# Gate-block stores moved from the scalar queue to the sync queue in quarters, with the expert-unit schedule and the row-sum schedule shifted to match

A Trainium2 kernel in raw Bass, reviewed for correctness before it was run.

## The reference

~~~python
import math
import jax, jax.numpy as jnp
from jax import lax
import numpy as np
D_MODEL = 1024
BATCH = 1
SEQ = 512
DEPTH = 1
DEC_BATCH = 8
DEC_SEQ = 8
PAST_LEN = 4096
PAGE_SIZE = 128
N_META = 16
NORM_EPS = 1e-6
CONV_A_DIM = D_MODEL
CONV_A_W = 3
SSD_INNER = 2 * D_MODEL
SSD_HEADDIM = 64
SSD_HEADS = SSD_INNER // SSD_HEADDIM
SSD_STATE = 128
SSD_GROUPS = 4
SSD_HPG = SSD_HEADS // SSD_GROUPS
SSD_CONV_W = 4
SSD_CONV_DIM = SSD_INNER + 2 * SSD_GROUPS * SSD_STATE
SSD_CHUNK = 128
IN_DIM = 3 * CONV_A_DIM + SSD_INNER + SSD_CONV_DIM + SSD_HEADS + 2 * D_MODEL
PEER_HEADS = 8
N_KEYS = 128
N_EXPERTS = N_KEYS * N_KEYS
PEER_TOPK = 16
PEER_QDIM = 256
PEER_HALF = PEER_QDIM // 2
PEER_BLOCK = 256
kernel_name = 'hybrid_shortconv_ssd_peer_step'
def rmsnorm(x, w):
    xf = x.astype(jnp.float32)
    inv = lax.rsqrt(jnp.mean(xf * xf, axis=-1, keepdims=True) + NORM_EPS)
    return (xf * inv).astype(x.dtype) * w.astype(x.dtype)
def causal_dwconv(x_padded, w):
    c = x_padded.shape[-1]
    return lax.conv_general_dilated(
        x_padded, w.astype(x_padded.dtype)[:, None, :], window_strides=(1,), padding='VALID',
        dimension_numbers=('NWC', 'WIO', 'NWC'), feature_group_count=c)
def split_in_proj(proj):
    sizes = (CONV_A_DIM, CONV_A_DIM, CONV_A_DIM, SSD_INNER, SSD_CONV_DIM, SSD_HEADS, D_MODEL, D_MODEL)
    points = np.cumsum(np.array(sizes))[:-1].tolist()
    return jnp.split(proj, points, axis=-1)
def ssd_chunked(x, dt, a, bm, cm, state0, chunk):
    b, L = x.shape[0], x.shape[1]
    nc = L // chunk
    x = x.reshape(b, nc, chunk, SSD_GROUPS, SSD_HPG, SSD_HEADDIM)
    dt = dt.reshape(b, nc, chunk, SSD_GROUPS, SSD_HPG)
    bm = bm.reshape(b, nc, chunk, SSD_GROUPS, SSD_STATE)
    cm = cm.reshape(b, nc, chunk, SSD_GROUPS, SSD_STATE)
    cum = jnp.cumsum(dt * a, axis=2)
    causal = jnp.tril(jnp.ones((chunk, chunk), dtype=bool))[:, :, None, None]
    seg = cum[:, :, :, None] - cum[:, :, None, :]
    decay = jnp.exp(jnp.where(causal, seg, -jnp.inf))
    cb = jnp.einsum('bcqgn,bckgn->bcqkg', cm, bm)
    w_qk = cb[..., None] * decay * dt[:, :, None]
    y_diag = jnp.einsum('bcqkgh,bckghp->bcqghp', w_qk, x)
    decay_end = jnp.exp(cum[:, :, -1:] - cum)
    chunk_states = jnp.einsum('bckgn,bckgh,bckghp->bcghpn', bm, decay_end * dt, x)
    chunk_decay = jnp.exp(cum[:, :, -1])
    def step(s, inp):
        d, cs = inp
        return d[..., None, None] * s + cs, s
    final, prev = lax.scan(step, state0, (jnp.moveaxis(chunk_decay, 1, 0), jnp.moveaxis(chunk_states, 1, 0)))
    prev = jnp.moveaxis(prev, 0, 1)
    y_off = jnp.einsum('bcqgn,bcghpn,bcqgh->bcqghp', cm, prev, jnp.exp(cum))
    y = (y_diag + y_off).reshape(b, L, SSD_GROUPS, SSD_HPG, SSD_HEADDIM)
    return y, final
def token_mixers(h, conv_a_prev, conv_ssd_prev, ssm_prev, segments,
                 w_in, conv_a_w, w_a_out, ssd_conv_w, ssd_conv_b, ssd_dt_bias, ssd_a_log,
                 ssd_d, ssd_norm_w, w_ssd_out, w_o):
    b, L, _ = h.shape
    dty = h.dtype
    a_b, a_c, a_x, z, xbc, dt_raw, g_a, g_b = split_in_proj(h @ w_in)
    u = a_c * a_x
    u_full = jnp.concatenate([conv_a_prev.astype(dty), u], axis=1)
    br_a = (a_b * causal_dwconv(u_full, conv_a_w)) @ w_a_out
    new_conv_a = u_full[:, u_full.shape[1] - (CONV_A_W - 1):]
    xbc_full = jnp.concatenate([conv_ssd_prev.astype(dty), xbc], axis=1)
    xbc_c = jax.nn.silu(causal_dwconv(xbc_full, ssd_conv_w) + ssd_conv_b.astype(dty))
    new_conv_ssd = xbc_full[:, xbc_full.shape[1] - (SSD_CONV_W - 1):]
    xs, bm, cm = jnp.split(xbc_c, [SSD_INNER, SSD_INNER + SSD_GROUPS * SSD_STATE], axis=-1)
    xh = xs.astype(jnp.float32).reshape(b, L, SSD_GROUPS, SSD_HPG, SSD_HEADDIM)
    bm = bm.astype(jnp.float32).reshape(b, L, SSD_GROUPS, SSD_STATE)
    cm = cm.astype(jnp.float32).reshape(b, L, SSD_GROUPS, SSD_STATE)
    dt = jax.nn.softplus(dt_raw.astype(jnp.float32) + ssd_dt_bias.astype(jnp.float32))
    dt = dt.reshape(b, L, SSD_GROUPS, SSD_HPG)
    a = -jnp.exp(ssd_a_log.astype(jnp.float32)).reshape(SSD_GROUPS, SSD_HPG)
    state = ssm_prev.astype(jnp.float32).reshape(b, SSD_GROUPS, SSD_HPG, SSD_HEADDIM, SSD_STATE)
    ys = []
    start = 0
    for length, chunk in segments:
        y_seg, state = ssd_chunked(xh[:, start:start + length], dt[:, start:start + length], a,
                                   bm[:, start:start + length], cm[:, start:start + length], state, chunk)
        ys.append(y_seg)
        start += length
    y = jnp.concatenate(ys, axis=1) + ssd_d.astype(jnp.float32).reshape(SSD_GROUPS, SSD_HPG, 1) * xh
    gated = (y.reshape(b, L, SSD_INNER) * jax.nn.silu(z.astype(jnp.float32))).reshape(b, L, SSD_GROUPS, -1)
    gated = gated * lax.rsqrt(jnp.mean(gated * gated, axis=-1, keepdims=True) + NORM_EPS)
    yn = gated.reshape(b, L, SSD_INNER).astype(dty) * ssd_norm_w.astype(dty)
    br_b = yn @ w_ssd_out
    merged = jax.nn.sigmoid(g_a) * br_a + jax.nn.sigmoid(g_b) * br_b
    new_ssm = state.reshape(b, SSD_HEADS, SSD_HEADDIM, SSD_STATE).astype(ssm_prev.dtype)
    return merged @ w_o, new_conv_a, new_conv_ssd, new_ssm
def peer(h, w_q, sub_keys, u_tab, v_tab):
    b, L, d = h.shape
    t = h.reshape(-1, d)
    n_tok = t.shape[0]
    n_blk = -(-n_tok // PEER_BLOCK)
    tp = jnp.pad(t, ((0, n_blk * PEER_BLOCK - n_tok), (0, 0))).reshape(n_blk, PEER_BLOCK, d)
    def block(tb):
        q = (tb @ w_q).reshape(PEER_BLOCK, PEER_HEADS, 2, PEER_HALF)
        s = jnp.einsum('thik,hink->thin', q, sub_keys.astype(q.dtype)).astype(jnp.float32)
        s_top, i_top = lax.top_k(s, PEER_TOPK)
        cand = (s_top[:, :, 0, :, None] + s_top[:, :, 1, None, :]).reshape(PEER_BLOCK, PEER_HEADS, PEER_TOPK * PEER_TOPK)
        best_s, best_c = lax.top_k(cand, PEER_TOPK)
        i1 = jnp.take_along_axis(i_top[:, :, 0], best_c // PEER_TOPK, axis=-1)
        i2 = jnp.take_along_axis(i_top[:, :, 1], best_c % PEER_TOPK, axis=-1)
        eid = i1 * N_KEYS + i2
        g = jax.nn.softmax(best_s, axis=-1)
        act = jax.nn.gelu(jnp.einsum('thkd,td->thk', u_tab[eid], tb).astype(jnp.float32), approximate=False)
        return jnp.einsum('thk,thkd->td', (g * act).astype(tb.dtype), v_tab[eid])
    out = lax.map(block, tp).reshape(-1, d)[:n_tok]
    return out.reshape(b, L, d)
def layer(x, conv_a_prev, conv_ssd_prev, ssm_prev, segments, lw):
    (norm_mix_w, w_in, conv_a_w, w_a_out, ssd_conv_w, ssd_conv_b, ssd_dt_bias, ssd_a_log, ssd_d,
     ssd_norm_w, w_ssd_out, w_o, norm_ffn_w, peer_w_q, peer_sub_keys, peer_u, peer_v) = lw
    mix, ca, cs, ss = token_mixers(rmsnorm(x, norm_mix_w), conv_a_prev, conv_ssd_prev, ssm_prev, segments,
                                   w_in, conv_a_w, w_a_out, ssd_conv_w, ssd_conv_b, ssd_dt_bias,
                                   ssd_a_log, ssd_d, ssd_norm_w, w_ssd_out, w_o)
    x = x + mix
    x = x + peer(rmsnorm(x, norm_ffn_w), peer_w_q, peer_sub_keys, peer_u, peer_v)
    return x, ca, cs, ss
def setup_inputs(seed: int = 0) -> dict:
    key = jax.random.key(seed)
    ks = jax.random.split(key, 32)
    f32 = jnp.float32
    nrm = lambda k, shape, scale: jax.random.normal(k, shape, f32) * scale
    dt_init = jnp.exp(jax.random.uniform(ks[10], (DEPTH, SSD_HEADS), f32, math.log(1e-3), math.log(1e-1)))
    return {
        'x_prompt': nrm(ks[0], (BATCH, SEQ, D_MODEL), 1.0),
        'x_sample': nrm(ks[1], (DEC_BATCH, DEC_SEQ, D_MODEL), 1.0),
        'state_conv_a': nrm(ks[2], (DEPTH, DEC_BATCH, CONV_A_W - 1, CONV_A_DIM), 1.0),
        'state_conv_ssd': nrm(ks[3], (DEPTH, DEC_BATCH, SSD_CONV_W - 1, SSD_CONV_DIM), 1.0),
        'state_ssm': nrm(ks[4], (DEPTH, DEC_BATCH, SSD_HEADS, SSD_HEADDIM, SSD_STATE), 0.1),
        'meta_tokens': nrm(ks[5], (N_META, D_MODEL), 1.0),
        'norm_mix_w': 1.0 + nrm(ks[6], (DEPTH, D_MODEL), 0.02),
        'w_in': nrm(ks[7], (DEPTH, D_MODEL, IN_DIM), D_MODEL ** -0.5),
        'conv_a_w': nrm(ks[8], (DEPTH, CONV_A_W, CONV_A_DIM), CONV_A_W ** -0.5),
        'w_a_out': nrm(ks[9], (DEPTH, CONV_A_DIM, D_MODEL), CONV_A_DIM ** -0.5),
        'ssd_conv_w': nrm(ks[11], (DEPTH, SSD_CONV_W, SSD_CONV_DIM), SSD_CONV_W ** -0.5),
        'ssd_conv_b': nrm(ks[12], (DEPTH, SSD_CONV_DIM), 0.01),
        'ssd_dt_bias': dt_init + jnp.log(-jnp.expm1(-dt_init)),
        'ssd_a_log': jnp.log(jax.random.uniform(ks[13], (DEPTH, SSD_HEADS), f32, 1.0, 16.0)),
        'ssd_d': 1.0 + nrm(ks[14], (DEPTH, SSD_HEADS), 0.1),
        'ssd_norm_w': 1.0 + nrm(ks[15], (DEPTH, SSD_INNER), 0.02),
        'w_ssd_out': nrm(ks[16], (DEPTH, SSD_INNER, D_MODEL), SSD_INNER ** -0.5),
        'w_o': nrm(ks[17], (DEPTH, D_MODEL, D_MODEL), D_MODEL ** -0.5),
        'norm_ffn_w': 1.0 + nrm(ks[18], (DEPTH, D_MODEL), 0.02),
        'peer_w_q': nrm(ks[19], (DEPTH, D_MODEL, PEER_HEADS * PEER_QDIM), D_MODEL ** -0.5),
        'peer_sub_keys': nrm(ks[20], (DEPTH, PEER_HEADS, 2, N_KEYS, PEER_HALF), PEER_HALF ** -0.5),
        'peer_u': nrm(ks[21], (DEPTH, N_EXPERTS, D_MODEL), D_MODEL ** -0.5),
        'peer_v': nrm(ks[22], (DEPTH, N_EXPERTS, D_MODEL), PEER_HEADS ** -0.5),
        'norm_final_w': 1.0 + nrm(ks[23], (D_MODEL,), 0.02),
    }
def reference(x_prompt, x_sample, state_conv_a, state_conv_ssd, state_ssm, meta_tokens,
              norm_mix_w, w_in, conv_a_w, w_a_out, ssd_conv_w, ssd_conv_b, ssd_dt_bias, ssd_a_log,
              ssd_d, ssd_norm_w, w_ssd_out, w_o, norm_ffn_w, peer_w_q, peer_sub_keys, peer_u, peer_v,
              norm_final_w):
    bp, s_len = x_prompt.shape[0], x_prompt.shape[1]
    bs, ds_len = x_sample.shape[0], x_sample.shape[1]
    dty = x_prompt.dtype
    meta = jnp.broadcast_to(meta_tokens.astype(dty)[None], (bp, N_META, D_MODEL))
    xp = jnp.concatenate([meta, x_prompt], axis=1)
    xs = x_sample
    seg_prompt = ((N_META, N_META), (s_len, SSD_CHUNK))
    seg_sample = ((ds_len, ds_len),)
    ca_p, cs_p, ss_p, ca_s, cs_s, ss_s = [], [], [], [], [], []
    for l in range(DEPTH):
        lw = (norm_mix_w[l], w_in[l], conv_a_w[l], w_a_out[l], ssd_conv_w[l], ssd_conv_b[l],
              ssd_dt_bias[l], ssd_a_log[l], ssd_d[l], ssd_norm_w[l], w_ssd_out[l], w_o[l],
              norm_ffn_w[l], peer_w_q[l], peer_sub_keys[l], peer_u[l], peer_v[l])
        zero_ca = jnp.zeros((bp, CONV_A_W - 1, CONV_A_DIM), dty)
        zero_cs = jnp.zeros((bp, SSD_CONV_W - 1, SSD_CONV_DIM), dty)
        zero_ss = jnp.zeros((bp, SSD_HEADS, SSD_HEADDIM, SSD_STATE), jnp.float32)
        xp, a1, a2, a3 = layer(xp, zero_ca, zero_cs, zero_ss, seg_prompt, lw)
        xs, b1, b2, b3 = layer(xs, state_conv_a[l], state_conv_ssd[l], state_ssm[l], seg_sample, lw)
        ca_p.append(a1); cs_p.append(a2); ss_p.append(a3)
        ca_s.append(b1); cs_s.append(b2); ss_s.append(b3)
    y_prompt = rmsnorm(xp[:, N_META:], norm_final_w)
    y_sample = rmsnorm(xs, norm_final_w)
    return (y_prompt, y_sample, jnp.stack(ca_p), jnp.stack(cs_p), jnp.stack(ss_p),
            jnp.stack(ca_s), jnp.stack(cs_s), jnp.stack(ss_s))
_drawn_inputs = setup_inputs
def setup_inputs(seed=0):
    import zlib
    import numpy as np
    out = dict(_drawn_inputs(seed))
    spreads = {}
    factors = {'ssd_conv_b': 3.666, 'ssd_norm_w': 8.775, 'norm_final_w': 24.361, 'norm_ffn_w': 12.853}
    for name, (base, spread) in spreads.items():
        noise = np.random.default_rng([zlib.crc32(name.encode()), seed]).standard_normal(out[name].shape)
        drawn = base * np.exp(spread * noise) if base else spread * noise
        out[name] = __import__('jax').numpy.asarray(drawn.astype(out[name].dtype))
    for name, factor in factors.items():
        out[name] = (out[name] * factor).astype(out[name].dtype)
    return out
~~~

## The kernel before

This version passed the check below.

Parts that the change does not touch are left out, as marked.

~~~python
from contextlib import ExitStack
import concourse.bass as bass
from concourse import mybir
ALU = mybir.AluOpType
ACT = mybir.ActivationFunctionType
AX = mybir.AxisListType
F32 = mybir.dt.float32
F32R = mybir.dt.float32r
BF16 = mybir.dt.bfloat16
U32 = mybir.dt.uint32
P = 128
D = 1024
KT = D // P
N_META, SEQ = 16, 512
DEC_B, DEC_L = 8, 8
TP = N_META + SEQ
TS = DEC_B * DEC_L
T = TP + TS
HF = T // 2
HP = TP - HF
TK = T - N_META
HK = TK // 2
EPS = 1e-6
HEADS, HEADDIM, STATE = 32, 64, 128
GROUPS, HPG = 4, 8
GW = HPG * HEADDIM
XT = 2 * D // P
CT = XT + 2 * GROUPS
HA, HS = 2, 3
LA = HA + TP + DEC_B * (HA + DEC_L)
LS = HS + TP + DEC_B * (HS + DEC_L)
CHUNKS = [(0, N_META)] + [(N_META + P * c, P) for c in range(SEQ // P)] + [(TP, TS)]
NC = len(CHUNKS)
PH, NKEYS, TOPK = 8, 128, 16
NS = P
ND = TK - NS
HALF = P // 2
TT = [(ND, PH)] + [(t, PH) for t in range(0, ND - HALF, P)] + [(ND - HALF, PH // 2)]
TB = 16
TW_ = TB // 2
NB = ND // TB
SB = 2 * TB
GI = 8
NG = NKEYS // GI
LOWEST = -3.0e38
NT = 8
NQ = T // NT
UT = [13, 17, 17, 17, 9]
M_TILE = [sum(UT[:j]) for j in range(len(UT) + 1)]
M_TOP = M_TILE[-1]
M_LEAD = M_TOP + 2
UB = [2 - ((b + 1) * 11 // NB - b * 11 // NB) for b in range(NB)]
M_BLOCK = [M_LEAD + sum(UB[:b]) for b in range(NB + 1)]
M_GATE = M_BLOCK[-1]
HS_ = 4
UG = 6
N_PICK = PH * TOPK
DOTS_T = [0, 16, 16, 16, 7]
DOTS_B = [2 + (b % 4 == 3) for b in range(NB)]
D_TAIL = sum(DOTS_T) + sum(DOTS_B)
TAIL = NKEYS - GI
assert M_GATE == TAIL
SEARCH = 6 * 2 * PH * (NKEYS + 192) + 6 * PH * (TOPK * TOPK + 192) + 2304 + 2 * 6400
N_DT, N_XBC, N_A, N_Z, N_GB, N_GA, N_AO, N_SO, N_WO, N_WQ = 1, CT, 3 * KT, XT, KT, KT, KT, 2 * KT, KT, 2 * KT
N_PARK = N_A + N_Z + N_GB
N_PRE = 4
N_RAW = 5
WARM = 20
Q_RAW = 4
XR = -(-T // P)
U_DT = 0
U_PRE = U_DT + N_DT
U_XBC = U_PRE + N_PRE
U_PARK = U_XBC + N_XBC
U_GA = U_PARK + N_PARK - N_PRE
U_AO = U_GA + N_GA
U_SO = U_AO + N_AO
U_WO = U_SO + N_SO
U_WQ = U_WO + N_WO
U_PEER = U_WQ + N_WQ
UNITS = U_PEER + 2 * NKEYS
PARKED = [*range(U_PRE, U_XBC), *range(U_PARK, U_GA)]
L_WO = U_SO + KT
L_SHIFT = U_WO - L_WO
TURN0 = 4
RAW = 4
STORED = [b for q in range(2) for a in range(2) for b in range(4 * a + 2 * q, 4 * a + 2 * q + 2)]
COLS = dict(mix=0, ffn=8, fin=16, ca=24, cs=48, cb=144, sn=168, dd=184)
NCOLS = 200
def dots_of(b):
    d0 = sum(DOTS_T) + sum(DOTS_B[:b])
    return range(d0, d0 + DOTS_B[b])
def tail_dots(u):
    n = N_PICK - D_TAIL
    return range(D_TAIL + u * n // GI, D_TAIL + (u + 1) * n // GI)
def sums_of(i):
    return range((i - GI) * N_PICK // TAIL, (i - GI + 1) * N_PICK // TAIL)
def rows_in_order():
    use = [(k, M_TILE[j] + (i + 1) * UT[j] // (n + 1))
           for j, n in enumerate(DOTS_T) for i, k in enumerate(range(sum(DOTS_T[:j]), sum(DOTS_T[:j + 1])))]
    use += [(k, M_BLOCK[b] + UB[b]) for b in range(NB) for k in dots_of(b)]
    use += [(k, TAIL + 1 + u) for u in range(GI) for k in tail_dots(u)]
    return use + [(N_PICK + k, TAIL + i) for i in range(GI, NKEYS) for k in sums_of(i)]
ROWS = rows_in_order()
PLACE = {k: j for j, (k, _) in enumerate(ROWS)}
def gathers_after(m):
    if m == UT[0] + 1:
        return range(UG)
    return [j + UG for j, (_, c) in enumerate(ROWS) if max(c + 2, UT[0] + 2) == m and j + UG < len(ROWS)]
def trunk(nc, xT, x_rows, units, keys, cols, heads, hist_a, hist_s, ssm_in, rows_u, rows_v,
          yT, new_a, new_s, ssm_p, ssm_s):
    gate_dram = nc.dram_tensor("gate_scratch", [2 * NG, P, NB // 2, GI // 2 * SB], F32).ap()
    spill = nc.dram_tensor("parked_tiles", [N_PARK, P, T], F32).ap()
    act_dram = nc.dram_tensor("activation_scratch", [TAIL, P, ND], F32).ap()
    base = ((nc.sbuf_base + 63) // 64) * 64
    end = nc.sbuf_usable_end
    with ExitStack() as ctx:
        def at(name, off, shape, dt=F32):
            n = 4
            for s in shape[1:]:
                n *= s
            assert base + off + n <= end, (name, off + n, end - base)
            return nc.alloc_sbuf_tensor_at(name, shape, dt, offset=base + off)
        def sem(name):
            return ctx.enter_context(nc.semaphore(name))
        TW = 4 * T
        LSB, LAB = ((4 * w + 31) // 32 * 32 for w in (LS, LA))
        def stack(start):
            pos = [start]
            def put(name, shape, dt=F32):
                n = 4
                for s in shape[1:]:
                    n *= s
                r = at(name, pos[0], shape, dt)
                pos[0] += (n + 31) // 32 * 32
                return r
            return put, pos
        const, pos = stack(0)
        ident = const("ident", [P, P])
# ... lines 140 to 150 left out
        A_HIST = pos[0]
# ... lines 152 to 155 left out
        R_HT = pos[0]
        R_RING = R_HT + 2 * KT * TW
        R_XS = R_RING + (RAW + 4) * 4 * D
        R1 = R_XS + XT * TW
        R_TMP = R1 + 2 * KT * TW
        R_X = R_TMP + 18400
        R_MA = R_X + KT * TW
# ... lines 163 to 167 left out
        g_lo = at("g_lo", R_HT + KT * TW, [P, KT, TK], F32R)
        raw = at("raw", R_RING, [P, RAW, D])
        w_hi = at("w_hi", R_RING + RAW * 4 * D, [P, 2, D], F32R)
        w_lo = at("w_lo", R_RING + (RAW + 2) * 4 * D, [P, 2, D], F32R)
        x = at("x", R_X, [P, KT, T])
        xs = at("xs", R_XS, [P, XT, T])
# ... lines 174 to 185 left out
        R_C = R1 + 2 * GROUPS * TW
# ... lines 187 to 193 left out
        NE = NC - 1 + DEC_B
# ... lines 195 to 199 left out
        rows.append(at("rows_last", spos[0] + 4 * TW + 3 * 640, [P, D]))
        assert spos[0] + 4 * TW + 3 * 640 + 4 * D <= R_X
        prev = scr("prev", [P, 3, DEC_B // 2, GW])
        wT = scr("wT", [P, HPG, P])
# ... lines 204 to 227 left out
        tk, tpos = stack(R1)
        sc = tk("sc", [P, 2 * PH, NKEYS])
        eq = at("eq", tpos[0], [P, PH, TOPK * TOPK], BF16)
        cand = tk("cand", [P, PH, TOPK * TOPK])
        key_sb = tk("key_sb", [P, 2 * PH, NKEYS])
        top = tk("top", [P, 2 * PH, TOPK])
        topi = tk("topi", [P, 2 * PH, TOPK], U32)
# ... lines 235 to 242 left out
        R_UG = R1 + 2 * 4 * NKEYS * SB
        assert max(tpos[0], R1 + 2 * GI * ND * 4) <= R_UG and R_UG + (UG - 1) * 4 * D <= R_X
        late, lpos = stack(A_HIST)
        e_hi0 = late("e_hi0", [P, D], F32R)
        pick0 = late("pick0", [P, N_PICK])
        dots = late("dots", [P, N_PICK])
        coef = late("coef", [P, N_PICK])
        assert lpos[0] <= R_HT
        mid, mpos = stack(R_MA)
        pickT = mid("pickT", [P, 3, ND])
        ge = [mid(f"ge{i}", [P, ND]) for i in range(2)]
        e_hi1 = mid("e_hi1", [P, D], F32R)
        eid = mid("eid", [P, N_PICK], U32)
        ug = [at(f"ug{i}", R_UG + i * 4 * D, [P, D]) for i in range(UG - 1)] + [mid(f"ug{UG - 1}", [P, D])]
        g_sum = at("g_sum", R_UG, [P, KT, NS])
# ... lines 258 to 260 left out
        oh_2 = at("oh_2", R_XS + 8 * TB * P, [P, 2, TB, P])
        gt = at("gt", R1, [P, 2, NKEYS, SB])
        p_hi = [at("p_hi0", R1, [P, GI, ND], F32R), at("p_hi1", R_HT, [P, GI, ND], F32R)]
        p_lo = [at("p_lo0", R1 + 4 * GI * ND, [P, GI, ND], F32R),
                at("p_lo1", R_HT + 4 * GI * ND, [P, GI, ND], F32R)]
        abuf = at("abuf", R_XS, [P, 2, GI // 2, ND])
        gbuf = at("gbuf", R_XS + 4 * GI * ND, [P, 2, NB // 2, GI // 2, SB])
        yo = at("yo", R_XS, [P, KT, TK])
        ps = ctx.enter_context(nc.psum_tensor("ps", [P, 8, 512], F32))
# ... lines 270 to 283 left out
        pair_banks = [ps[:, 6:8, :], ps[:, 4:6, :]]
        ld = [sem(f"unit_loaded{i}") for i in range(RAW)]
        s_wbeg = sem("split_begun")
        s_whi = sem("weights_hi")
        s_w = sem("weights_split")
        s_unit = sem("unit_used")
        s_accf = [sem("acc0_read"), sem("acc1_read")]
# ... lines 291 to 371 left out
        s_gm = sem("gates_built")
        s_gt = sem("gates_copied")
        s_gs = sem("gates_stored")
        s_gl = [sem("gates_loaded0"), sem("gates_loaded1")]
        s_al = [sem("activations_loaded0"), sem("activations_loaded1")]
# ... lines 377 to 394 left out
        s_out = sem("states_stored")
        block = ctx.enter_context(nc.Block())
        def halves(a):
            return a.rearrange("p (a t) -> p a t", a=2)
        def squares_of(i):
            return sqg[i % 4][:] if i < XT else sq[i % 2][:, 0:TK]
        def kept(a):
            return a[:, N_META:]
        def pieces(a, line, h):
            tail = line[:, h + TP:].rearrange("p (b r) -> p b r", b=DEC_B)
            return [(a[:, 0, :], line[:, h:h + HF]), (a[:, 1, 0:HP], line[:, h + HF:h + TP]),
                    (a[:, 1, HP:HF].rearrange("p (b r) -> p b r", b=DEC_B), tail[:, :, h:])]
        def sample_view(a):
            return a.rearrange("p (b r) -> p b r", b=DEC_B)
        def line_out(cv, h):
            return sample_view(cv[:, h + TP:])[:, :, 0:DEC_L]
        def normed_rows(r, k, n):
            return halves(hf[k % 2][:, 0:n]) if k % 2 else ps[:, 4:6, 0:n // 2]
        def cxb_of(i):
            return 2 if i == 0 else (i - 1) % 2
        def c_(name, i):
            return col[:, COLS[name] + i:COLS[name] + i + 1]
        @block.sync
        def _(sp_):
            sp_.dma_start(col[:], cols).then_inc(s_col, 16)
            sp_.dma_start(raw[:, 0, :], units[0]).then_inc(ld[0], 16)
            for i in range(4):
                sp_.dma_start(x[:, 2 * i:2 * i + 2], xT[:, 2 * i:2 * i + 2]).then_inc(s_x[i], 16)
            sp_.dma_start(raw[:, 1, :], units[1]).then_inc(ld[1], 16)
            for i in range(XR):
                sp_.dma_start(rows[i][:], x_rows[:, i]).then_inc(s_xt[i], 16)
            sp_.dma_start(raw[:, 2, :], units[2]).then_inc(ld[2], 16)
            sp_.dma_start(hd[:, 0:2], heads).then_inc(s_in, 16)
            sp_.dma_start(raw[:, 3, :], units[3]).then_inc(ld[3], 16)
            sp_.dma_start(hista[:], hist_a).then_inc(s_in, 16)
            sp_.dma_start(hists[:], hist_s).then_inc(s_in, 16)
            def stream(n, r):
                sp_.wait_ge(s_w, n - RAW + 1)
                sp_.dma_start(raw[:, r, :], units[bass.ds(n, 1)].rearrange("a p k -> (a p) k")).then_inc(ld[r], 16)
            with sp_.Fori(1, UNITS // RAW) as i:
                for r in range(RAW):
                    stream(i * RAW + r, r)
            for n in range(UNITS // RAW * RAW, UNITS):
                sp_.wait_ge(s_w, n - RAW + 1)
                sp_.dma_start(raw[:, n % RAW, :], units[n]).then_inc(ld[n % RAW], 16)
        @block.gpsimd
        def _(pool):
            chain = [0]
            def link(ins):
                chain[0] += 1
                ins.then_inc(s_pc, 1)
                pool.wait_ge(s_pc, chain[0])
            pool.memset(ones, 1.0)
            pool.memset(ident[:], 0.0)
            pool.memset(causal[:], 1.0)
            pool.memset(smask[:], 1.0)
            pool.iota(iota_i[:], [[1, P]], base=0, channel_multiplier=0)
            link(pool.memset(rowmask[:], 1.0))
            pool.affine_select(out=ident[:], in_=ident[:], compare_op=ALU.not_equal, fill=1.0, base=0,
                               pattern=[[-1, P]], channel_multiplier=1)
            pool.affine_select(out=causal[:], in_=causal[:], compare_op=ALU.is_ge, fill=0.0, base=0,
                               pattern=[[1, P]], channel_multiplier=-1)
            pool.affine_select(out=smask[:], in_=smask[:], compare_op=ALU.is_ge, fill=0.0, base=0,
                               pattern=[[DEC_L, DEC_B], [1, DEC_L]], channel_multiplier=-1)
            link(pool.affine_select(out=rowmask[:], in_=rowmask[:], compare_op=ALU.is_ge, fill=0.0, base=0,
                                    pattern=[[-DEC_L, DEC_B]], channel_multiplier=1))
            pool.affine_select(out=smask[:], in_=smask[:], compare_op=ALU.is_ge, fill=0.0, base=0,
                               pattern=[[-DEC_L, DEC_B], [0, DEC_L]], channel_multiplier=1)
            pool.tensor_copy(iota[:], iota_i[:])
            pool.affine_select(out=rowmask[:], in_=rowmask[:], compare_op=ALU.is_ge, fill=0.0,
                               base=DEC_L - 1, pattern=[[DEC_L, DEC_B]], channel_multiplier=-1)\
                .then_inc(s_c, 1)
            def split_unit(r, s, landed, used, hi_done):
                pool.wait_ge(ld[r], landed)
                if used is not None:
                    pool.wait_ge(s_unit, used)
                pool.sem_inc(s_wbeg, 1)
                pool.tensor_scalar(w_hi[:, s, :], raw[:, r, :], 1.0, 1.0, ALU.mult, ALU.mult).then_inc(s_whi, 1)
                pool.wait_ge(s_whi, hi_done)
                pool.tensor_tensor(w_lo[:, s, :], raw[:, r, :], w_hi[:, s, :].bitcast(F32), ALU.subtract)\
                    .then_inc(s_w, 1)
            for n in range(RAW):
                split_unit(n, n % 2, 16, n - 1 if n >= 2 else None, n + 1)
            with pool.Fori(1, U_PEER // RAW) as i:
                for r in range(RAW):
                    split_unit(r, r % 2, i * 16 + 16, i * RAW + r - 1, i * RAW + r + 1)
            for n in range(U_PEER // RAW * RAW, U_PEER):
                split_unit(n % RAW, n % 2, 16 * (n // RAW + 1), n - 1, n + 1)
            def gather(j):
                if j >= UG:
                    pool.wait_ge(s_ud, j - UG + 1)
                k = ROWS[j][0]
                table, k = (rows_u, k) if k < N_PICK else (rows_v, k - N_PICK)
                pool.indirect_dma_start(
                    out=ug[j % UG][:], out_offset=None, in_=table,
                    in_offset=bass.IndirectOffsetOnAxis(ap=eid[:, k:k + 1], axis=0)).then_inc(s_ug[j % UG], 16)
            for m in range(2 * NKEYS):
                n = U_PEER + m
                pool.wait_ge(s_ehi, m + 1)
                pool.wait_ge(s_unit, n - 1)
                pool.tensor_tensor(w_lo[:, n % 2, :], raw[:, n % RAW, :], e_hi[m % HS_].bitcast(F32), ALU.subtract)\
                    .then_inc(s_w, 1)
                if m == UT[0] + 1:
                    pool.wait_ge(s_eid, 1)
# ... lines 499 to 501 left out
        def _(pe):
# ... lines 503 to 518 left out
            def part(n, k0, k1, mov=(h_hi, h_lo), L=None):
                L = n if L is None else L
                if k0 == 0:
                    if L >= 2:
                        pe.wait_ge(s_accf[L % 2], L // 2)
                    pe.wait_ge(s_w, n + 1)
                unit(n, L, *mov, ks=(k0, k1))
            def tile(n, L, mov_hi, mov_lo, units_=1):
                if L >= 2:
                    pe.wait_ge(s_accf[L % 2], L // 2)
                for u in range(units_):
                    pe.wait_ge(s_w, n + u + 1)
                    unit(n + u, L, mov_hi, mov_lo, u * KT, u == 0, u == units_ - 1)
            def square_sum(i, first, last_one):
# ... lines 533 to 556 left out
            def first_tile(n, L, mov, ready):
                units_ = mov[0].shape[1] // KT
                for k in range(KT * units_):
# ... lines 560 to 563 left out
                    if k1 == 0:
                        pe.wait_ge(s_w, n + u + 1)
                    unit(n + u, L, *mov, u * KT, u == 0, u == units_ - 1, ks=(k1, k1 + 1))
            def as_ready(n, L, mov, ready, count):
# ... lines 568 to 600 left out
            for c, (t0, n) in enumerate(CHUNKS):
                sample = c == NC - 1
                for g in range(GROUPS):
                    s = c * GROUPS + g
                    ch = slice(t0, t0 + n)
                    Bg, Cg = bc[:, g, ch], bc[:, GROUPS + g, ch]
                    ys = s - GROUPS
# ... lines 608 to 663 left out
                    if sample:
                        for q_ in range(4):
# ... lines 666 to 669 left out
                            for a in range(2):
                                half = slice(a * n // 2, (a + 1) * n // 2)
                                last = mm(pair_banks[q_ % 2][:, a, :], bTm[half, 4 * a + q_, :], xde[half, :],
                                          start=True, stop=True)
# ... lines 674 to 724 left out
            pe.wait_ge(s_key, 16)
            L0 = U_PEER - L_SHIFT
            def expert_unit(m, c, half, mov, t0, parts=None):
                par = (L0 + c) % 2
                pe.wait_ge(s_w, U_PEER + 1 + m)
                pe.wait_ge(s_accf[par], half)
                hi, lo = e_hi[c], w_lo[:, (U_PEER + c) % 2, :]
                for k in range(KT):
                    if parts:
# ... lines 734 to 754 left out
            for j in range(len(TT)):
# ... lines 756 to 762 left out
                if j:
                    if j + 1 < len(TT):
                        pe.wait_ge(s_scs, j + 2)
                    pe.wait_ge(s_pk, j + 1)
                    parts = [slice(0, P)] if TT[j][1] == PH else [slice(0, HALF), slice(HALF, P)]
                    for i in range(3):
                        for p_ in parts:
# ... lines 770 to 772 left out
            def gates(b, par, first):
                pe.wait_ge(s_oh, b + 1)
                pe.wait_ge(s_ow, b + 1)
                if not first:
                    pe.wait_ge(s_gt, b)
                for j in range(TB):
                    last = mm(ps[:, 4 + j // 4, j % 4 * P:(j % 4 + 1) * P], oh_g[:, par, j, :], oh_2[:, par, j, :],
                              start=True, stop=True)
                last.then_inc(s_gm, 1)
            for m in range(M_TOP, M_LEAD):
                activations(m)
            pe.wait_ge(s_pks, len(TT) - 1)
            for b in range(NB):
                gates(b, b % 2, b == 0)
                for m in range(M_BLOCK[b], M_BLOCK[b + 1]):
                    activations(m)
            for m in range(M_GATE, NKEYS):
                activations(m)
            def outputs(g, par):
                with pe.Fori(0, KT // HS_) as j:
                    pe.wait_ge(s_p, g * GI + GI)
                    for c in range(HS_):
                        expert_unit(g * KT + j * HS_ + (NKEYS + c), c, g * (KT // 2) + j * 2 + (L0 + NKEYS + c) // 2,
                                    (p_hi[par], p_lo[par]), 0)
            for u in range(KT):
                m = NKEYS + u
                expert_unit(m, m % HS_, (L0 + m) // 2, (p_hi[0], p_lo[0]), 0, s_p if u == 0 else None)
            outputs(1, 1)
            with pe.Fori(1, NG // 2 - 1) as i:
                for par in range(2):
                    outputs(i * 2 + par, par)
            outputs(NG - 2, 0)
            pe.wait_ge(s_osb, 1)
            for k in range(KT):
                last = pe.transpose(turned_rows[:, k], osb[:, k * P:(k + 1) * P], ident[:])
            last.then_inc(s_ot, 1)
            outputs(NG - 1, 1)
            added_squares(2 + GROUPS)
            spread_out(2 + GROUPS)
        @block.scalar
        def _(act):
# ... lines 814 to 999 left out
            def group_squares(g):
# ... lines 1001 to 1005 left out
                else:
                    i0 = 4 * (g - 2)
                    b0 = N_A + N_Z + i0
                    act.dma_start(sgb[:, i0:i0 + 4, :], spill[b0:b0 + 4, :, 0:TK].rearrange("a p t -> p a t"))\
                        .then_inc(s_gbl[g - 2], 16)
            act.wait_ge(s_unit, U_AO)
# ... lines 1012 to 1030 left out
            def query_copy(j, out):
                L = U_WQ - L_SHIFT + j
                act.wait_ge(s_unit, U_WQ + j + 1)
                return act.activation(halves(out), acck[L % 2], ACT.Copy)
            def unscaled_query(j):
                query_copy(j, qu[:, j, :]).then_inc(s_qu, 1)
# ... lines 1037 to 1048 left out
            def expert_hi(m, i=None, quads=1):
                n = U_PEER + m
                step = 0 if i is None else i * (4 * quads)
                act.wait_ge(ld[n % RAW], 16 * (n // RAW + 1) + (step * 4 if i is not None else 0))
                act.wait_ge(s_unit, n - HS_ + 1 + step)
                act.activation(e_hi[m % HS_], raw[:, n % RAW, :], ACT.Copy).then_inc(s_ehi, 1)
            for j in range(Q_RAW, N_WQ):
                link(query_copy(j, q[:, j, :]))
# ... lines 1057 to 1061 left out
                if j >= N_WQ - HS_:
                    expert_hi(j - (N_WQ - HS_))
            L0 = U_PEER - L_SHIFT
            def gelu(m, half, b, first=False):
                par = (L0 + b) % 2
                if not first and m < TAIL:
                    act.wait_ge(s_as[b], half * 16)
                act.wait_ge(s_unit, U_PEER + 1 + m)
                if m >= TAIL:
                    u = m - TAIL
                    act.activation(abuf[:, u // 4, u % 4, :], accp[par], ACT.Gelu).then_inc(s_accf[par], 1)
                    return
                act.activation(ge[b][:], accp[par], ACT.Gelu).then_inc(s_accf[par], 1)
                act.wait_ge(s_accf[par], (L0 + b) // 2 + 1 + half)
                act.dma_start(act_dram[bass.ds(m, 1)].rearrange("a p t -> (a p) t"), ge[b][:])\
                    .then_inc(s_as[b], 16)
            def activated(m):
                gelu(m, m // 2, m % 2, m < 2)
                expert_hi(m + HS_)
            def scores_out(j):
                nb = TT[j][1] // 2
                act.wait_ge(s_sc, j + 1)
                if j:
                    act.wait_ge(s_scf, j)
                act.activation(sc[:, 0:4 * nb].rearrange("p (a b) k -> p a (b k)", a=nb), ps[:, 4:4 + nb, :],
                               ACT.Copy).then_inc(s_scs, 1)
            scores_out(0)
            for j in range(len(TT)):
                m0, n = M_TILE[j], UT[j]
                heads = TT[j][1]
                for m in range(m0, m0 + n):
                    if m == m0 + n // 2 and j + 1 < len(TT):
                        scores_out(j + 1)
                    if m == m0 + 3 * n // 4 + 1:
                        act.wait_ge(s_be, j + 1)
                        act.activation(best[:, 0:heads], best[:, 0:heads], ACT.Exp).then_inc(s_bx, 1)
                    activated(m)
                if j:
                    act.wait_ge(s_pkT, j)
                    n = P if heads == PH else HALF
                    act.activation(pickT[:, :, TT[j][0]:TT[j][0] + n],
                                   S0[:, 0:3 * P].rearrange("p (a t) -> p a t", a=3)[:, :, 0:n],
                                   ACT.Copy).then_inc(s_pks, 1)
            def gates_out(b):
                B, part_ = b // 2, b % 2
                act.wait_ge(s_gm, b + 1)
                if B >= 2 and part_ == 0:
                    act.wait_ge(s_gs, 16 * (B - 1))
                act.activation(gt[:, B % 2, :, part_ * TB:(part_ + 1) * TB],
                               ps[:, 4:8, :].rearrange("p a (t i) -> p i (a t)", i=P),
                               ACT.Copy).then_inc(s_gt, 1)
                if part_:
                    act.wait_ge(s_gt, b + 1)
                    act.dma_start(gate_dram[:, :, B].rearrange("g p a -> p g a"),
                                  gt[:, B % 2].rearrange("p (g i) t -> p g (i t)", g=2 * NG)).then_inc(s_gs, 16)
            def weigh(b):
                act.wait_ge(s_eq, b + 1)
                for j in range(TW_, TB):
                    oh = oh_g[:, b % 2, j, :]
                    t = b * TB + j
                    last = act.activation(oh, oh, ACT.Copy, scale=pickT[:, 2, t:t + 1])
                last.then_inc(s_ow, 1)
            activated(M_TOP)
            act.wait_ge(s_pks, len(TT) - 1)
            weigh(0)
            activated(M_TOP + 1)
            for b in range(NB):
                gates_out(b)
                if b + 1 < NB:
                    weigh(b + 1)
                for m in range(M_BLOCK[b], M_BLOCK[b + 1]):
                    activated(m)
            def load_acts(g, hb):
                act.dma_start(abuf[:, hb], act_dram[bass.ds((g - 1) * GI + hb * (GI // 2), GI // 2)]
                              .rearrange("m p t -> p m t")).then_inc(s_al[hb], 16)
            def load_gates(g, hb):
                act.dma_start(gbuf[:, hb].rearrange("p b i t -> p b (i t)"),
                              gate_dram[bass.ds(g * 2 + hb, 1)].rearrange("a p b i -> (a p) b i"))\
                    .then_inc(s_gl[hb], 16)
            def load_half(g, hb):
                load_acts(g, hb)
                load_gates(g, hb)
            def hi_part(g, u, par):
                act.wait_ge(s_pm, g * GI + u + 1)
                act.activation(p_hi[par][:, u, :], abuf[:, u // 4, u % 4, :], ACT.Copy).then_inc(s_phi, 1)
            for u in range(GI):
                activated(TAIL + u)
                if u < 2:
                    act.wait_ge(s_gs, 16 * (NB // 2))
                    load_gates(0, u)
                hi_part(0, u, 0)
                if u == 5:
                    act.wait_ge(s_as[0], 8 * TAIL)
                    act.wait_ge(s_as[1], 8 * TAIL)
                    act.wait_ge(s_p, GI // 2)
                    load_half(1, 0)
            act.wait_ge(s_ud, N_PICK)
            act.activation(dots[:], dots[:], ACT.Gelu).then_inc(s_act, 1)
            act.wait_ge(s_p, GI)
            load_half(1, 1)
            def group(g, par, load, i=None):
                g0 = par if i is not None else g
                for u in range(GI):
                    hi_part(g, u, par)
                    expert_hi(NKEYS + (g0 - 1) * GI + u + HS_, i, 4)
                    if load and u % 4 == 3:
                        act.wait_ge(s_p, g * GI + u + 1)
                        load_half(g + 1, u // 4)
            group(1, 1, True)
            with act.Fori(1, NG // 2 - 1) as i:
                group(i * 2, 0, True, i)
                group(i * 2 + 1, 1, True, i)
            group(NG - 2, 0, True)
            group(NG - 1, 1, False)
            act.wait_ge(s_ud, 2 * N_PICK)
            act.activation(osb[:].rearrange("p (a t) -> p a t", a=2), acc_rows, ACT.Copy).then_inc(s_osb, 1)
            for m in range(2 * NKEYS - HS_, 2 * NKEYS):
                expert_hi(m)
            act.wait_ge(s_xs, 1)
            for k in range(KT):
                act.wait_ge(s_x2, GI * (NG - 1) + k + 1)
                square(KT + XT + k, kept(x[:, k, :]))
            deviation(2 + GROUPS)
            for k in range(KT):
                act.wait_ge(s_yo, k + 1)
                act.dma_start(yT[:, k], yo[:, k, :]).then_inc(s_yd, 16)
            act.wait_ge(s_out, 48)
            act.wait_ge(s_yd, 16 * KT)
        @block.vector
        def _(dve):
# ... lines 1192 to 1205 left out
            def diagonals(nq, n, i):
                return tt_(spread[0:nq, 0:n * nq].rearrange("p (a b) -> p a b", a=n),
                           ident[0:nq, 0:nq].unsqueeze(1).to_broadcast([nq, n, nq]),
                           i.unsqueeze(2).to_broadcast([nq, n, nq]), ALU.mult)
# ... lines 1210 to 1225 left out
            def normed(r, w, out_lo, out_hi, beside=None):
                n = out_lo.shape[2]
                for k in range(KT + 1):
# ... lines 1229 to 1239 left out
                    if beside:
                        beside(k)
            def unscaled_lo(i0, w, k, hi, lo):
                dve.wait_ge(s_uhi, i0 + k + 1)
                stt(lo[:, k, :], x[:, k, T - lo.shape[2]:], c_(w, k), hi[:, k, :].bitcast(F32), ALU.mult, ALU.subtract)\
                    .then_inc(s_u, 1)
# ... lines 1246 to 1266 left out
            def scale_parked(k):
                b = {0: 0, 4: 1, 7: 2}.get(k)
                if b is None:
                    return
                scale_stage(b)
            def scale_stage(b):
# ... lines 1273 to 1292 left out
            for i in range(4):
                part_ = slice(HEADS * i, HEADS * (i + 1))
                last = stt(dq[32:64, i * wq:(i + 1) * wq], pk[0][part_, :], 0.0, pkp[1][part_, :], ALU.max, ALU.add)
            link(last)
            link(ts_(sp[1][:], dq[32:64, :], hd[0:HEADS, 2:3], -1.0, ALU.mult, ALU.mult))
# ... lines 1298 to 1321 left out
            for j in range(CT):
                line, cv = line_s[j % 2], cv_s[j % 2]
                W = LS - HS
# ... lines 1325 to 1340 left out
            for c, (t0, n) in enumerate(CHUNKS):
                sample = c == NC - 1
                mask = smask[:].rearrange("p b r -> p (b r)") if sample else causal[0:n, 0:n]
                for g in range(GROUPS):
                    s = c * GROUPS + g
                    hs = slice(g * HPG, (g + 1) * HPG)
                    def per_head(i, w, n=n):
                        return dqT[0:n, c, i * 32 + g * HPG:i * 32 + (g + 1) * HPG].unsqueeze(2)\
                            .to_broadcast([n, HPG, w])
                    if c == 0:
# ... lines 1351 to 1417 left out
            for i in range(KT):
                W = LA - HA
# ... lines 1420 to 1422 left out
                C, X, B = (cxb[cxb_of(i)][:, a, :] for a in range(3))
# ... lines 1424 to 1467 left out
            for j in range(KT):
                L = U_SO + j
# ... lines 1470 to 1486 left out
            for j in range(KT):
                L = L_WO + j
# ... lines 1489 to 1512 left out
            def top16(vals, idx, src, rows, cols, step):
                for i in range(rows):
                    last = dve.max(vals[:, i, 0:8], src[:, i, :])
                    step(cols)
                link(last)
# ... lines 1518 to 1522 left out
                for i in range(rows):
                    last = dve.max(vals[:, i, 8:16], src[:, i, :])
                    step(cols)
                link(last)
# ... lines 1527 to 1530 left out
            def row_landed(k):
                j = PLACE[k]
                dve.wait_ge(s_ug[j % UG], 16 * (j // UG + 1))
                return ug[j % UG][:].rearrange("p (a t) -> p a t", a=2)
            def row_dot(k):
                rows = row_landed(k)
                dve.tensor_tensor_reduce(rows, rows, h_rows, 1.0, 0.0, ALU.mult, ALU.add, dots[:, k:k + 1])\
                    .then_inc(s_ud, 1)
            def row_sum(k):
                rows = row_landed(N_PICK + k)
                if k:
                    dve.wait_ge(s_ud, PLACE[N_PICK + k])
                    stt(acc_rows, rows, coef[:, k:k + 1], acc_rows, ALU.mult, ALU.add).then_inc(s_ud, 1)
                else:
                    ts_(acc_rows, rows, coef[:, 0:1], None, ALU.mult).then_inc(s_ud, 1)
            for j, (t0, heads) in enumerate(TT):
# ... lines 1547 to 1553 left out
                dve.wait_ge(s_scs, j + 1)
                top16(top, topi, sc, rows, NKEYS + 192, step)
                dve.sem_inc(s_scf, 1)
                pair = top[:, 0:rows].rearrange("p (h i) k -> p h i k", i=2)
# ... lines 1558 to 1590 left out
                if j == 0:
                    dve.tensor_copy(pick0[:], pick[:, 2, 0:np_])
                    link(stt(coef[:], pick[:, 0, 0:np_], float(NKEYS), pick[:, 1, 0:np_], ALU.mult, ALU.add))
                    dve.tensor_copy(eid[:], coef[:]).then_inc(s_eid, 1)
                    dve.wait_ge(s_hr, 1)
# ... lines 1596 to 1610 left out
            one_hots(0, 0)
            for b in range(NB):
                if b + 1 < NB:
                    one_hots(b + 1, (b + 1) % 2)
                for d in dots_of(b):
                    row_dot(d)
            dve.wait_ge(s_gt, NB)
            L0 = U_PEER - L_SHIFT + NKEYS
            def add_tile(g, u):
                p_ = (L0 + u) % 2
                dve.wait_ge(s_unit, g * KT + (U_PEER + NKEYS + u + 1))
                xu = x[:, u, N_META:N_META + ND]
                tt_(xu, xu, accp[p_], ALU.add).then_inc(s_x2, 1)
                dve.wait_ge(s_x2, g * KT + u + 1)
                dve.sem_inc(s_accf[p_], 1)
            def expert_gate(i):
                g, u = divmod(i, GI)
                if g == 0:
                    m = U_PEER - L_SHIFT + TAIL + u
                    dve.wait_ge(s_accf[m % 2], m // 2 + 1)
                elif u % 4 == 0:
# ... lines 1632 to 1647 left out
            link(tt_(coef[:], dots[:], pick0[:], ALU.mult))
            for i in range(GI, NKEYS):
                for k in sums_of(i):
                    row_sum(k)
# ... lines 1652 to 1670 left out
def inputs_of(x_prompt, x_sample, state_conv_a, state_conv_ssd, state_ssm, meta_tokens, norm_mix_w, w_in,
# ... lines 1672 to 1674 left out
    A = lambda a: np.asarray(a)
# ... lines 1676 to 1708 left out
    heads = np.ascontiguousarray(np.tile(np.stack([A(ssd_dt_bias)[0], A(ssd_a_log)[0]], 1), (P // HEADS, 1)))
# ... lines 1710 to 1717 left out
OUTS = dict(yT=(P, KT, TK), new_a=(P, KT, 1 + DEC_B, HA), new_s=(P, CT, 1 + DEC_B, HS),
# ... lines 1719 to 1729 left out
def kernel(**inputs):
# ... lines 1731 to 1735 left out
    args = [nc.dram_tensor(k, a.shape, mybir.dt.from_np(a.dtype), kind="ExternalInput").ap()
            for k, a in arrays.items()]
    args += [nc.dram_tensor(k, s, F32, kind="ExternalOutput").ap() for k, s in OUTS.items()]
# ... lines 1739 to 1742 left out
~~~

## The change

The scalar engine no longer issues the stores of the finished gate blocks to `gate_dram`. The sync engine issues them instead, between the loads of the weight units, in four quarters per pair of blocks so that no single store holds up the unit stream for long. One expert unit is moved out of the gate blocks (`UB` now sums to 44) and is run between the last block and the tail. The value-row sums start four steps later, at `GI + GI // 2`, and are spread over the remaining steps.

~~~diff
--- before.py
+++ after.py
@@ -48,9 +48,9 @@
 UT = [13, 17, 17, 17, 9]
 M_TILE = [sum(UT[:j]) for j in range(len(UT) + 1)]
 M_TOP = M_TILE[-1]
 M_LEAD = M_TOP + 2
-UB = [2 - ((b + 1) * 11 // NB - b * 11 // NB) for b in range(NB)]
+UB = [2 - ((b + 1) * 12 // NB - b * 12 // NB) for b in range(NB)]
 M_BLOCK = [M_LEAD + sum(UB[:b]) for b in range(NB + 1)]
 M_GATE = M_BLOCK[-1]
 HS_ = 4
 UG = 6
@@ -58,9 +58,10 @@
 DOTS_T = [0, 16, 16, 16, 7]
 DOTS_B = [2 + (b % 4 == 3) for b in range(NB)]
 D_TAIL = sum(DOTS_T) + sum(DOTS_B)
 TAIL = NKEYS - GI
-assert M_GATE == TAIL
+assert M_GATE == TAIL - 1
+GQ = 4
 SEARCH = 6 * 2 * PH * (NKEYS + 192) + 6 * PH * (TOPK * TOPK + 192) + 2304 + 2 * 6400
 N_DT, N_XBC, N_A, N_Z, N_GB, N_GA, N_AO, N_SO, N_WO, N_WQ = 1, CT, 3 * KT, XT, KT, KT, KT, 2 * KT, KT, 2 * KT
 N_PARK = N_A + N_Z + N_GB
 N_PRE = 4
@@ -93,9 +94,10 @@
 def tail_dots(u):
     n = N_PICK - D_TAIL
     return range(D_TAIL + u * n // GI, D_TAIL + (u + 1) * n // GI)
 def sums_of(i):
-    return range((i - GI) * N_PICK // TAIL, (i - GI + 1) * N_PICK // TAIL)
+    i0 = GI + GI // 2
+    return range(max(i - i0, 0) * N_PICK // (NKEYS - i0), max(i - i0 + 1, 0) * N_PICK // (NKEYS - i0))
 def rows_in_order():
     use = [(k, M_TILE[j] + (i + 1) * UT[j] // (n + 1))
            for j, n in enumerate(DOTS_T) for i, k in enumerate(range(sum(DOTS_T[:j]), sum(DOTS_T[:j + 1])))]
     use += [(k, M_BLOCK[b] + UB[b]) for b in range(NB) for k in dots_of(b)]
@@ -430,9 +432,25 @@
             sp_.dma_start(hists[:], hist_s).then_inc(s_in, 16)
             def stream(n, r):
                 sp_.wait_ge(s_w, n - RAW + 1)
                 sp_.dma_start(raw[:, r, :], units[bass.ds(n, 1)].rearrange("a p k -> (a p) k")).then_inc(ld[r], 16)
-            with sp_.Fori(1, UNITS // RAW) as i:
+            def store_gates(B, i):
+                sp_.wait_ge(s_gt, 2 * B + 2)
+                gs = slice(2 * NG // GQ * i, 2 * NG // GQ * (i + 1))
+                sp_.dma_start(gate_dram[gs, :, B].rearrange("g p a -> p g a"),
+                              gt[:, B % 2].rearrange("p (g i) t -> p g (i t)", g=2 * NG)[:, gs]).then_inc(s_gs, 16)
+            i0, i1 = (U_PEER + M_LEAD) // RAW, -(-(U_PEER + TAIL + GI) // RAW)
+            with sp_.Fori(1, i0) as i:
+                for r in range(RAW):
+                    stream(i * RAW + r, r)
+            for n in range(i0 * RAW, i1 * RAW):
+                sp_.wait_ge(s_w, n - RAW + 1)
+                sp_.dma_start(raw[:, n % RAW, :], units[n]).then_inc(ld[n % RAW], 16)
+                for B in range(NB // 2):
+                    for i in range(GQ):
+                        if n == U_PEER + M_BLOCK[2 * B + 1] + 6 + (i * 3 // GQ if B + 1 < NB // 2 else 0):
+                            store_gates(B, i)
+            with sp_.Fori(i1, UNITS // RAW) as i:
                 for r in range(RAW):
                     stream(i * RAW + r, r)
             for n in range(UNITS // RAW * RAW, UNITS):
                 sp_.wait_ge(s_w, n - RAW + 1)
@@ -1105,16 +1123,12 @@
             def gates_out(b):
                 B, part_ = b // 2, b % 2
                 act.wait_ge(s_gm, b + 1)
                 if B >= 2 and part_ == 0:
-                    act.wait_ge(s_gs, 16 * (B - 1))
+                    act.wait_ge(s_gs, 16 * GQ * (B - 1))
                 act.activation(gt[:, B % 2, :, part_ * TB:(part_ + 1) * TB],
                                ps[:, 4:8, :].rearrange("p a (t i) -> p i (a t)", i=P),
                                ACT.Copy).then_inc(s_gt, 1)
-                if part_:
-                    act.wait_ge(s_gt, b + 1)
-                    act.dma_start(gate_dram[:, :, B].rearrange("g p a -> p g a"),
-                                  gt[:, B % 2].rearrange("p (g i) t -> p g (i t)", g=2 * NG)).then_inc(s_gs, 16)
             def weigh(b):
                 act.wait_ge(s_eq, b + 1)
                 for j in range(TW_, TB):
                     oh = oh_g[:, b % 2, j, :]
@@ -1130,8 +1144,10 @@
                 if b + 1 < NB:
                     weigh(b + 1)
                 for m in range(M_BLOCK[b], M_BLOCK[b + 1]):
                     activated(m)
+            for m in range(M_GATE, TAIL):
+                activated(m)
             def load_acts(g, hb):
                 act.dma_start(abuf[:, hb], act_dram[bass.ds((g - 1) * GI + hb * (GI // 2), GI // 2)]
                               .rearrange("m p t -> p m t")).then_inc(s_al[hb], 16)
             def load_gates(g, hb):
@@ -1146,9 +1162,9 @@
                 act.activation(p_hi[par][:, u, :], abuf[:, u // 4, u % 4, :], ACT.Copy).then_inc(s_phi, 1)
             for u in range(GI):
                 activated(TAIL + u)
                 if u < 2:
-                    act.wait_ge(s_gs, 16 * (NB // 2))
+                    act.wait_ge(s_gs, 16 * GQ * (NB // 2))
                     load_gates(0, u)
                 hi_part(0, u, 0)
                 if u == 5:
                     act.wait_ge(s_as[0], 8 * TAIL)
~~~

## The check

The check is the build for the chip, then a run in the instruction-level simulator with its race detector on. The run must end, and the outputs must be finite and agree with the reference within bounds. The ways it can end:

A. it passes
B. a data race: two accesses to the same memory (SBUF, PSUM or DRAM) that nothing orders, a PSUM bank conflict among them
C. a semaphore race: a wait that different increments can meet, or an increment or clear that is not ordered with a wait and can change what the wait sees
D. deadlock or hang: instructions wait on each other for ever, whether the build finds the cycle, the simulator stops, or the run times out
E. NaN or inf turns up in an output or on the way
F. wrong values: finite, but they differ from the reference by more than the check allows
G. a read of memory that was never written or still holds another tile's data, or an access out of bounds
H. the build refuses the kernel: no space, an operand or instruction that the hardware rules do not allow, or a check of the builder such as low-precision accumulation
I. the chip stops the program with an error

## The review, before the run

**Constants.** `U_PEER` = 129, `UNITS` = 385, `NB` = 28, `M_LEAD` = 75, `TAIL` = 120. The new `UB` sums to 56 − 12 = 44, so `M_GATE` = 119 and `assert M_GATE == TAIL - 1` holds. PE still runs `range(M_GATE, NKEYS)`. ACT gains `range(M_GATE, TAIL)`, which is unit 119, so each unit has exactly one gelu. `s_as` still gets 60 stores per parity, which matches `8 * TAIL` = 960.

**Unit stream.** `i0` = 204 // 4 = 51 and `i1` = ceil(257 / 4) = 65. The pieces cover units 4..203, 204..259, 260..383 and 384, with no gap or repeat. Every piece keeps `wait_ge(s_w, n - RAW + 1)`, so reuse of `raw` is guarded as before.

**Stores issued.** The slot is n = 135 + `M_BLOCK[2B+1]` + {0, 0, 1, 2}. `M_BLOCK[2B+1]` runs 77, 80, 83, 86, 90, …, 112, 115, 118, so the slots run from 212 to 253, all inside the unrolled range. The last block puts all four quarters at 253. That makes 56 stores and 896 increments, equal to `16 * GQ * (NB // 2)`. Consecutive odd blocks are at least 3 units apart, so the quarters stay in block order.

**Shapes.** Each quarter covers 8 of the 32 groups. Both sides are [128, 8, 128] float32, and the four slices tile the old transfer exactly.

**`gt`.** ACT writes it; the SP queue reads it after `wait_ge(s_gt, 2 * B + 2)`, when both halves are complete. Block B overwrites the buffer of B−2 only after `s_gs` ≥ 64(B−1), which counts all quarters of blocks 0..B−2. `p_hi0` and `p_lo0` overlay `gt`. ACT waits for 896 before its first `hi_part`, and `p_lo0` should follow through `s_phi`, although that DVE code is among the lines left out.

**`gate_dram`.** The ACT loads come after the same wait for 896.

**Least trusted: the shared `s_gs`.** Quarters of B−1 may be in flight while ACT waits for 64(B−1), so in principle partial increments could mix. The earlier version had the same structure: at `gates_out(2B)`, stores B−2 and B−1 were both issued on one queue, and the wait was for 16(B−1). It passed. All increments still come from a single queue. On silicon the DMA page of the Trainium skill advises one semaphore per in-flight slot.

**Deadlock, SP on `s_gt`.** To reach slot m = `M_BLOCK[2B+1]` + 6, SP needs unit m−4 split. That needs PE to have used unit `M_BLOCK[2B+1]`, so `gates(2B+1)` is already done. Before `gates_out(2B+1)`, ACT needs loads only through `M_BLOCK[2B+1]` + 3, which are already issued.

**Deadlock, ACT on `s_gs`.** `gates_out(2B+4)` needs the last quarter of B, issued with unit `M_BLOCK[2B+1]` + 8. That needs unit +4 split, hence +2 used by PE. Three blocks hold at least 4 units, so ACT has already finished gelu for unit +3 and issued `expert_hi` well past +4. The gathers Pool must pass first need DVE dots no later than block 2B+1, which need PE only through `gates(2B)`. For the final wait, SP reaches n = 253 once PE has used unit 118, and ACT waits after unit 120. All close.

**Row schedule.** The new `sums_of` is empty for i = 8..11, then covers 0..127 once in order, ending with two at i = 127. Use times stay non-decreasing: dots in the blocks 77..119, tail 121..128, sums 132..247. `gathers_after` therefore issues every row in order, the last at m = 244. Pool at m = `TAIL` + i + 2 waits for the DVE sums of step i. By analogy with the old spacing, DVE there needs PE only through about unit `TAIL` + i − 1. Rows are gathered about five steps ahead.

**Numerics.** The order of additions is unchanged.

**Not visible.** The hidden lines could rely on `M_GATE == TAIL`; every visible use is a range bound.

Chances: A 0.84, B 0.03, C 0.05, D 0.04, E 0.005, F 0.015, G 0.01, H 0.01, I 0.00

Forecast: A

## The result

The version failed with a semaphore race.

~~~text
SemaphoreRace: Activation (I-16345) waits for semaphore $209 gates_stored >= 64, which can be met by SP (I-281) (incremented it to 64) and also by SP (I-291) (incremented it to 112): on hardware the wait may pass after either.
~~~

## The repair

A later version passed the same check. Against the failing version:

~~~diff
--- before.py
+++ after.py
@@ -367,19 +367,19 @@
         s_bx = sem("softmax_exp")
         s_pk = sem("picks_ready")
         s_pkT = sem("picks_turned")
         s_pks = sem("picks_copied")
         s_eq = sem("one_hots_compared")
         s_oh = sem("one_hots_ready")
         s_ow = sem("one_hots_weighted")
         s_gm = sem("gates_built")
         s_gt = sem("gates_copied")
-        s_gs = sem("gates_stored")
+        s_gs = [sem("gates_stored0"), sem("gates_stored1")]
         s_gl = [sem("gates_loaded0"), sem("gates_loaded1")]
         s_al = [sem("activations_loaded0"), sem("activations_loaded1")]
         s_as = [sem("activations_stored0"), sem("activations_stored1")]
         s_scf = sem("scores_read")
         s_ehi = sem("expert_weights_hi")
         s_gp = sem("sample_columns_ready")
         s_hr = sem("sample_rows_ready")
         s_eid = sem("expert_ids_ready")
         s_ug = [sem(f"rows_gathered{i}") for i in range(UG)]
@@ -431,19 +431,19 @@
             sp_.dma_start(hista[:], hist_a).then_inc(s_in, 16)
             sp_.dma_start(hists[:], hist_s).then_inc(s_in, 16)
             def stream(n, r):
                 sp_.wait_ge(s_w, n - RAW + 1)
                 sp_.dma_start(raw[:, r, :], units[bass.ds(n, 1)].rearrange("a p k -> (a p) k")).then_inc(ld[r], 16)
             def store_gates(B, i):
                 sp_.wait_ge(s_gt, 2 * B + 2)
                 gs = slice(2 * NG // GQ * i, 2 * NG // GQ * (i + 1))
                 sp_.dma_start(gate_dram[gs, :, B].rearrange("g p a -> p g a"),
-                              gt[:, B % 2].rearrange("p (g i) t -> p g (i t)", g=2 * NG)[:, gs]).then_inc(s_gs, 16)
+                              gt[:, B % 2].rearrange("p (g i) t -> p g (i t)", g=2 * NG)[:, gs]).then_inc(s_gs[B % 2], 16)
             i0, i1 = (U_PEER + M_LEAD) // RAW, -(-(U_PEER + TAIL + GI) // RAW)
             with sp_.Fori(1, i0) as i:
                 for r in range(RAW):
                     stream(i * RAW + r, r)
             for n in range(i0 * RAW, i1 * RAW):
                 sp_.wait_ge(s_w, n - RAW + 1)
                 sp_.dma_start(raw[:, n % RAW, :], units[n]).then_inc(ld[n % RAW], 16)
                 for B in range(NB // 2):
                     for i in range(GQ):
@@ -1118,19 +1118,19 @@
                     act.wait_ge(s_pkT, j)
                     n = P if heads == PH else HALF
                     act.activation(pickT[:, :, TT[j][0]:TT[j][0] + n],
                                    S0[:, 0:3 * P].rearrange("p (a t) -> p a t", a=3)[:, :, 0:n],
                                    ACT.Copy).then_inc(s_pks, 1)
             def gates_out(b):
                 B, part_ = b // 2, b % 2
                 act.wait_ge(s_gm, b + 1)
                 if B >= 2 and part_ == 0:
-                    act.wait_ge(s_gs, 16 * GQ * (B - 1))
+                    act.wait_ge(s_gs[B % 2], 16 * GQ * (B // 2))
                 act.activation(gt[:, B % 2, :, part_ * TB:(part_ + 1) * TB],
                                ps[:, 4:8, :].rearrange("p a (t i) -> p i (a t)", i=P),
                                ACT.Copy).then_inc(s_gt, 1)
             def weigh(b):
                 act.wait_ge(s_eq, b + 1)
                 for j in range(TW_, TB):
                     oh = oh_g[:, b % 2, j, :]
                     t = b * TB + j
                     last = act.activation(oh, oh, ACT.Copy, scale=pickT[:, 2, t:t + 1])
@@ -1157,19 +1157,20 @@
             def load_half(g, hb):
                 load_acts(g, hb)
                 load_gates(g, hb)
             def hi_part(g, u, par):
                 act.wait_ge(s_pm, g * GI + u + 1)
                 act.activation(p_hi[par][:, u, :], abuf[:, u // 4, u % 4, :], ACT.Copy).then_inc(s_phi, 1)
             for u in range(GI):
                 activated(TAIL + u)
                 if u < 2:
-                    act.wait_ge(s_gs, 16 * GQ * (NB // 2))
+                    for i in range(2):
+                        act.wait_ge(s_gs[i], 16 * GQ * (NB // 4))
                     load_gates(0, u)
                 hi_part(0, u, 0)
                 if u == 5:
                     act.wait_ge(s_as[0], 8 * TAIL)
                     act.wait_ge(s_as[1], 8 * TAIL)
                     act.wait_ge(s_p, GI // 2)
                     load_half(1, 0)
             act.wait_ge(s_ud, N_PICK)
             act.activation(dots[:], dots[:], ACT.Gelu).then_inc(s_act, 1)
~~~

## Why

**The lines.** All 56 quarter stores increment one semaphore, through `.then_inc(s_gs, 16)` in `store_gates`. The scalar engine frees a half of `gt` on a running total of that semaphore: `act.wait_ge(s_gs, 16 * GQ * (B - 1))`. That total counts blocks 0 to B−2, but quarters of block B−1 can already be in flight on the same semaphore when the wait executes.

**The numbers.** The wait for 64 is `gates_out(4)`, where B = 2. `M_BLOCK` runs 75, 77, 79, 80, 82, so block 0's quarters go out with units 212, 212, 213 and 214, and block 1's with 215, 215, 216 and 217. If they complete in issue order, block 0 raises `s_gs` to 64 and block 1 to 80, 96, 112 and 128. The tool's "incremented it to 64" is then block 0's last quarter, and "incremented it to 112" is block 1's third.

The instruction numbers agree. From the store at unit 214 (I-281) there follow a wait, a load and two wait-and-store pairs at unit 215 (282 to 287), then a wait, a load, a wait and a store at unit 216 (288 to 291).

**The missing order.** On the scalar engine the code order is `gates_out(3)`, `weigh(4)`, `activated(80)`, `activated(81)`, `gates_out(4)`.
- The third quarter of block 1 needs `s_gt` ≥ 4, which `gates_out(3)` gives.
- It also needs unit 216's `wait_ge(s_w, 213)`, so the split of unit 212, m = 83. Before that split GpSimd waits for `s_ehi` ≥ 84, which `activated(79)` gives, and for `s_unit` ≥ 211.
- `activated(81)` waits for the same `s_unit` ≥ 211.

So the sync engine may issue that store before the scalar engine reaches its wait. Nothing makes block 1's increments follow the wait, and nothing makes block 0's arrive before block 1's. A value of 64 therefore does not say whose increments made it up.

**The repair.** `s_gs` becomes two semaphores. `.then_inc(s_gs[B % 2], 16)` counts each `gt` half separately, and the wait becomes `act.wait_ge(s_gs[B % 2], 16 * GQ * (B // 2))`. At B = 2 it needs 64 on `s_gs[0]`, and only block 0's four quarters have been issued there. Block 2's stores wait for `s_gt` ≥ 6, which needs `gates_out(4)` and `gates_out(5)`, both after that wait. The same holds for each B: `B // 2` earlier blocks of that parity, 64 each, and no later increment possible until the wait has passed.

This is a cure, because each wait now asks for everything issued on its semaphore. The loop in the tail follows from the split: `16 * GQ * (NB // 4)` = 448 on each, seven blocks of four quarters. The old final wait for 896 was a full total and was not the one reported. The printed repair changes only `s_gs` lines. `UB`, `sums_of`, the divided unit stream and the quartering all stayed and passed.

**Not settled.** The version before also waited for 16(B−1) with the store of block B−1 already issued, and it passed. Nothing shown says why the checker accepted that. There the stores were issued in the waiting engine's own program; here another engine issues them, which may be the difference. Nor is it shown why the tool names the increment to 112 and not the one to 80.

## On a chip

By the Trainium skill's DMA page, yes: completion is not FIFO per issuing engine, and two in-flight DMAs that share a semaphore can meet a wait before the first has landed. With 16 increments per quarter, fourteen DMA engines at 4, one at 5 and one at 3 already sum to 64, so `gates_out` could overwrite `gt` partitions that a lagging engine has still to store, and wrong gates would reach `gate_dram`. How often that would happen is not shown; no chip run is printed.

## The review in hindsight

The review named `s_gs` as the least trusted place and described the mechanism: "Quarters of B−1 may be in flight while ACT waits for 64(B−1), so in principle partial increments could mix." It then closed the point with "The earlier version had the same structure" and "It passed", and gave C 0.05.

Two things were assumed there. One was that a pass of the old form carries over, although the stores had moved from the waiting engine's own stream to another engine. Before, exactly two stores had been issued when `gates_out(4)` waited; now the number of block 1's quarters issued depends on how far the sync engine has run.

The other was that "All increments still come from a single queue" is reassuring. The DMA page says the opposite about completion on one queue.

Counting slot 216 against `activated(81)`, which both need `s_unit` ≥ 211, would have shown block 1's increments unordered with the wait. The neighbouring `s_as`, `s_al`, `s_gl` and `ld` already keep one semaphore per slot or parity. The checks of the stream pieces, the store count and the deadlocks were borne out when the repaired version passed with the same pieces, slots and stores.

## What to carry to other kernels

When DMA stores share a semaphore, whichever engine issues them, check every wait on it, and check again when the stores move to another engine's queue: a wait for part of what may have been issued can be met by a later store's increments. A pass of the old form does not carry over, even with the same wait formula. Give each reused buffer slot its own semaphore, and check that each wait asks for the full total issued on it and that the next increment is ordered after the wait. Issuing all stores from one queue does not order their completions.
